# A change to a kernel

A Trainium2 kernel in Tile. Each change is traced through the code before it is run; then its result is given, and at the end why.

## The inputs

From the reference program:

~~~python
D_MODEL = 2048
BATCH = 1
SEQ = 128
DEPTH = 2
DEC_BATCH = 1
DEC_SEQ = 512
PAST_LEN = 256
GRID_W = 64
HEAD_DIM = 128
Q_BLOCK = 128
WINDOW = 128
ROPE_THETA = 10000.0
EPS = 1e-6
NEG_INF = -1e30
N_EVEN = (DEPTH + 1) // 2
N_ODD = DEPTH // 2
MIX_W = D_MODEL
HALF_W = MIX_W // 2
A_HEADS = HALF_W // HEAD_DIM
A_KV = A_HEADS // 4
A_GROUP = A_HEADS // A_KV
A_W = A_HEADS * HEAD_DIM
A_KV_W = A_KV * HEAD_DIM
B_W = HALF_W
C_HEADS = HALF_W // (2 * HEAD_DIM)
C_V_DIM = 2 * HEAD_DIM
C_QK_W = 2 * C_HEADS * HEAD_DIM
C_W = C_HEADS * C_V_DIM
D_HEADS = HALF_W // HEAD_DIM
D_KV = D_HEADS // 4
D_GROUP = D_HEADS // D_KV
D_W = D_HEADS * HEAD_DIM
D_KV_W = D_KV * HEAD_DIM
EVEN_SPLIT = (A_W, A_KV_W, A_KV_W, A_W, B_W, B_W, B_W, B_W)
ODD_SPLIT = (C_QK_W, C_QK_W, C_W, C_W, D_W, D_KV_W, D_KV_W, D_W)
EVEN_IN = sum(EVEN_SPLIT)
ODD_IN = sum(ODD_SPLIT)
kernel_name = 'hybrid_diffusion_prefix_trunk_step'
~~~

The reference program's inputs, by name, type and shape:

~~~text
x_prompt: float32 [1, 128, 2048]
x_sample: float32 [1, 512, 2048]
cache_a_k: float32 [1, 1, 2, 256, 128]
cache_a_v: float32 [1, 1, 2, 256, 128]
cache_c_k: float32 [1, 1, 2, 4, 256, 128]
cache_c_v: float32 [1, 1, 4, 256, 256]
cache_d_k: float32 [1, 1, 2, 256, 128]
cache_d_v: float32 [1, 1, 2, 256, 128]
c: float32 [1, 2048]
c_ctx: float32 [2048]
norm_g: float32 [2, 2048]
ada_w: float32 [2, 2048, 6144]
ada_b: float32 [2, 6144]
ev_w_in: float32 [1, 2048, 6656]
ev_w_out: float32 [1, 2048, 2048]
a_q_norm: float32 [1, 128]
a_k_norm: float32 [1, 128]
a_sink: float32 [1, 8]
b_conv: float32 [1, 3, 1024]
od_w_in: float32 [1, 2048, 6656]
od_w_out: float32 [1, 2048, 2048]
c_q_norm: float32 [1, 128]
c_k_norm: float32 [1, 128]
c_lambda: float32 [1, 4, 128]
c_out_norm: float32 [1, 256]
d_q_norm: float32 [1, 128]
d_k_norm: float32 [1, 128]
~~~

## The kernel

This version passes the check below. Parts that the changes do not touch are left out, as marked.

~~~python
import math
from contextlib import ExitStack
import ml_dtypes
import numpy as np
import concourse.bass as bass
import concourse.tile as tile
from concourse import mybir
from concourse._compat import with_exitstack
F32 = mybir.dt.float32
F32R = mybir.dt.float32r
BF16 = mybir.dt.bfloat16
AF = mybir.ActivationFunctionType
# ... lines 13 to 16 left out
P = 128
D = 2048
KT = D // P
NS = 512
NP = 128
NT = NS + NP
HALF = NT // 2
# ... lines 24 to 31 left out
OD = {n: o for n, o in zip(("cq", "ck", "cv", "cg", "dq", "dk", "dv", "dg"),
                           (0, 1024, 2048, 3072, 4096, 5120, 5376, 5632))}
P_BUFS = 4
W_BUFS = 4
TRANS = [0, 3, 4, 5]
GRACE = 3
RAW_AHEAD = 5
SPLIT_AHEAD = 3
# ... lines 40 to 53 stand in the diff
    pS = ctx.enter_context(tc.tile_pool(name="pS", bufs=1, space=PSUM))
    pT = ctx.enter_context(tc.tile_pool(name="pT", bufs=2, space=PSUM))
    def psT():
        return pT.tile([P, 512], F32, tag="T", name="T")
    def load_rows(dst, name):
        nc.sync.dma_start(dst, I[name][0].partition_broadcast(P))
    pools = {}
    def open_pool(name):
        pools[name] = tc.tile_pool(name=name, bufs=1, reuse_waits="tile")
        pools["cur"] = pools[name].__enter__()
    def close(name):
        pools.pop(name).__exit__(None, None, None)
# ... lines 66 to 68 left out
    sT = const.tile([P, KT, 32], F32, name="sT")
# ... lines 70 to 73 left out
    rows_a = wpool.tile([P, P], F32, tag="raw", name="rows_a")
    def x_load(b):
        src = I["x_sample"][0, b * P:(b + 1) * P, :] if b < 4 else I["x_prompt"][0]
        ts = []
        for g in range(2):
            ts.append(hpool.tile([P, 1024], F32, tag=f"h{15 - 2 * b - g}", name="xb"))
# ... lines 80 to 87 left out
    rows_b = wpool.tile([P, P], F32, tag="raw", name="rows_b")
# ... lines 89 to 96 left out
    th = wpool.tile([32, P], F32, tag="raw", name="th")
    A.activation(th, rows_a[0:32, :], AF.Tanh, scale=0.5)
    V.scalar_tensor_tensor(out=rows_a[0:32, :], in0=th, scalar=1.0, in1=rows_a[0:32, :],
                           op0=ALU.add, op1=ALU.mult)
# ... lines 101 to 129 left out
    def ada_on_pe(l, cb, h=0, n=4, spare=()):
        acc, m, wd = psT(), 2 if spare else 32 // n, n * P
        order, ws = list(range(KT)), []
# ... lines 133 to 159 left out
    def ada_on_dve(blocks, tags, parts=1, tie=lambda: None):
        wt, wd = tags[2:5], 512 // parts
        bufs = 3 if wt[0] == wt[1] else 1
        for l, cb in blocks:
# ... lines 164 to 196 left out
            ready.add((l, cb))
            yield
    ready = set()
    def need(l, n, fill):
        while (l, 8 + n // 4) not in ready:
            next(fill)
    def split(hi, lo, x):
        A.activation(hi, x, AF.Copy)
        V.tensor_sub(lo, x, hi)
    hs = {}
    def new_h(k):
# ... lines 208 to 216 stand in the diff
    def split_w(raw):
        wh = wpool.tile(raw.shape, F32R, tag="wh", name="wh")
        wl = wpool.tile(raw.shape, F32R, tag="wl", name="wl")
        split(wh, wl, raw)
        mark[0] = wl[:, 0, 0:1]
        return wh, wl
    HV = ((0, slice(0, HALF)), (1, slice(HALF, NT)))
    def proj_q(pp, part, qd, pos, halves=HV, alone=False, js=(0, 4)):
        wh, wl = part
        for half_i, sl in halves:
            ps = pp[half_i][:, 0:HALF]
            for j in range(*js):
                hi, lo = hs[qd * 4 + j]
                i = j - js[0]
                PE.matmul(ps, wh[:, i, :], hi[:, sl], start=(j == js[0] if alone else (pos == 0 and j == 0)), stop=False)
                PE.matmul(ps, wh[:, i, :], lo[:, sl], start=False, stop=False)
                PE.matmul(ps, wl[:, i, :], hi[:, sl], start=False, stop=(j == js[1] - 1 if alone else (pos == 3 and j == 3)))
    def new_pp(i):
        if i == 2:
            t = pS.tile([P, 1024], F32, tag="S", name="Sp")
            return t[:, 0:512], t[:, 512:1024]
        return tuple(pproj.tile([P, 512], F32, tag=f"p{h}{i}", name=f"p{h}") for h in "ab")
    prep, attn = [], []
    def advance(queue, n):
        for g in queue[:n]:
            if next(g, DONE) is DONE:
                queue.remove(g)
    def drain(queue):
        while queue:
            advance(queue, 1)
    credit, pace = [0.0], [0.0]
    def slot(fill=None, rate=0.0, steps=1.0):
        advance(prep, len(prep))
        pace[0] += steps
        while pace[0] >= 1.0:
            advance(attn, 1)
            pace[0] -= 1.0
        credit[0] += rate
        while credit[0] >= 1.0:
# ... lines 256 to 262 stand in the diff
            sums = {n: lead_pool.tile([P, NT], F32, name=f"sum{n}") for n in trans}
            held = [n for n in range(2 + len(trans)) if n not in trans]
            leads = [n for m in range(len(held) + 1) for n in trans[m:m + 1] + held[m:m + 1]]
            leads += trans[len(held) + 1:]
        else:
            leads, held, lp = list(range(min(3, len(jobs)) if make_h else 0)), [], None
        lead = len(leads)
        pps = {n: (sums[n][:, 0:HALF], sums[n][:, HALF:NT]) if n in trans
# ... lines 271 to 277 stand in the diff
            for hv in [HV[:1], HV[1:]] if by_half and pos == 0 else [HV]:
                for k in range(4 * qd + js[0], 4 * qd + js[1]):
                    make_h(k, hv) if by_half else make_h(k)
                for n in leads:
# ... lines 282 to 288 stand in the diff
                        for i, sl in HV:
                            if ui == 0:
                                A.copy(pps[n][i], pp[i][:, 0:HALF])
                            else:
                                V.tensor_add(pps[n][i], pps[n][i], pp[i][:, 0:HALF])
                        if summed:
# ... lines 295 to 301 stand in the diff
        raws, parts = {}, {}
        def run_ahead(t):
            for i in range(len(raws), min(t + RAW_AHEAD, len(quarters))):
                raws[i] = load_raw(w_ap, *quarters[i])
                j = len(parts)
                if j < t + SPLIT_AHEAD and j <= i:
                    parts[j] = split_w(raws[j])
            for j in range(len(parts), min(t + SPLIT_AHEAD, len(quarters))):
                parts[j] = split_w(raws[j])
        def begin(fn, pp):
            g = fn(pp)
            if g is not None:
                prep.append(g)
                advance(prep, 1)
        def settle():
            while pending:
                n = pending.pop(0)
                drain(prep)
# ... lines 320 to 322 left out
            drain(prep)
        pending = list(range(lead))
        if lead == len(jobs):
            def go_on():
# ... lines 327 to 339 left out
        for i in range(lead, len(jobs)):
# ... lines 341 to 362 left out
            drain(prep)
# ... lines 364 to 369 left out
    def run_pairs(cols, w_ap, mov, room, begin, part, done, tail):
# ... lines 371 to 411 left out
        ops, parts = {}, {}
        q1, z, u2, u4 = room
# ... lines 414 to 452 left out
        for i, (p, name) in enumerate(seq):
            ps, rows_ = pproj.tile([P, 512], F32, tag=f"p{'ab'[i % 2]}{i // 2 % 2}", name="pq")[:, 0:HALF], mov[MOV[name]]
            for h in range(2):
                wh, wl = parts[2 * i + h]
                for j in range(4):
                    hi, lo = rows_(4 * h + j)
# ... lines 459 to 477 left out
        s = ap.tile([P, NT], F32, tag="stg", name="stg", bufs=2)
        for i, sl in HV:
            A.copy(s[:, sl], pp[i][:, 0:HALF])
        return s
    def to_rows(src, sample):
        t = psT()
        for i, b in enumerate(range(4) if sample else (4,)):
# ... lines 485 to 488 left out
    def gate(ap, pp, dst):
        t = ap.tile([P, NT], F32, tag="stg", name="gt_t", bufs=2)
        for i, sl in HV:
            A.activation(t[:, sl], pp[i][:, 0:HALF], AF.Tanh, scale=0.5)
            V.scalar_tensor_tensor(out=dst[:, sl], in0=t[:, sl], scalar=1.0, in1=pp[i][:, 0:HALF],
                                   op0=ALU.add, op1=ALU.mult)
    def k_gen(ap, pp, tag, src, gain, new_out):
        raw = ap.tile([P, 2, P], F32, tag="ctxk", name="ctxk", bufs=1)
        nc.sync.dma_start(raw, src.rearrange("(c p) d -> p c d", p=P))
        x = stage(ap, pp)
# ... lines 499 to 505 stand in the diff
                A.activation(junk, t[:, i * P:(i + 1) * P], AF.Square, accum_out=ss[:, b:b + 1])
            if sample:
                V.tensor_mul(kg[:, 0:4, :], t.rearrange("p (b f) -> p b f", b=4),
# ... lines 509 to 511 left out
        r = small.tile([P, 5], F32, tag="r", name="r")
        V.tensor_scalar(ss, ss, 1.0 / P, EPS, ALU.mult, ALU.add)
# ... lines 514 to 516 left out
        m1 = ap.tile([P, 4, P], F32, tag="rp", name="m1", bufs=3)
        m2 = ap.tile([P, 4, P], F32, tag="rp", name="m2", bufs=3)
# ... lines 519 to 522 left out
        V.scalar_tensor_tensor(out=z[:, :, 0, :], in0=x[:, :, 1, :], scalar=-1.0, in1=sinR,
                               op0=ALU.mult, op1=ALU.mult)
# ... lines 525 to 528 left out
        drain(attn)
        hi, lo = (ap.tile([P, 896], F32R, tag=tag + t, name=tag + t) for t in "hl")
        st[tag] = (hi, lo)
# ... lines 532 to 539 left out
    def q_gen(ap, pp, tag, gain, then=None, wait=True):
        x = ap.tile([P, NT], F32, tag="stg", name="qx", bufs=2)
        sq = ap.tile([P, NT], F32, tag="stg", name="qsq", bufs=2)
        for i, sl in HV:
            A.activation(x[:, sl], pp[i][:, 0:HALF], AF.Copy, scale=gain)
            A.activation(sq[:, sl], pp[i][:, 0:HALF], AF.Square)
        sw = ap.tile([P, NS], F32, tag="rp", name="qsw", bufs=3)
# ... lines 547 to 549 left out
        m = ap.tile([P, NS], F32, tag="rp", name="qm", bufs=3)
# ... lines 551 to 554 left out
        for g, o in enumerate((0, 256, 384)):
            PE.matmul(ss[32 * g:32 * g + 32, 0:256], ones, sq[:, o:o + 256], start=True, stop=True,
                      tile_position=(0, 32 * g))
        sb = ap.tile([96, 256], F32, tag="qs", name="qs", bufs=1)
        A.copy(sb, ss[0:96, 0:256])
        if wait:
            yield
        t = psT()
        for j in range(2):
            PE.transpose(t[:, j * 96:(j + 1) * 96], sb[:, j * P:(j + 1) * P], ident[0:96, 0:96])
# ... lines 565 to 575 stand in the diff
        if then:
            attn.append(then())
    def ctx_v(ap, src, hi, lo, w):
        raw = ap.tile([P, 2, w], F32, tag="ctxv", name="ctxv", bufs=1)
        nc.sync.dma_start(raw, src.rearrange("(c p) d -> p c d", p=P))
        split(hi[:, 0:2, :], lo[:, 0:2, :], raw)
    def v_gen(ap, pp, src, new_out, w=P, j=0, then=None):
        x = stage(ap, pp)
        yield
        if j == 0:
            drain(attn)
            st["v"] = tuple(ap.tile([P, 7, w], F32R, tag=t, name=t) for t in ("vh", "vl"))
            ctx_v(ap, src, *st["v"], w)
        hi, lo = st["v"]
        cols = slice(j * P, (j + 1) * P)
# ... lines 591 to 599 left out
    def soft(ap, width, s, n, rsc, nsink=None, sink=None):
        nm = small.tile([P, 1], F32, tag="nm", name="nm")
        V.tensor_reduce(nm, s, axis=AX.X, op=ALU.max, negate=True)
# ... lines 603 to 606 left out
        p = ap.tile([P, width], F32, tag="P", name="p", bufs=P_BUFS)
# ... lines 608 to 616 left out
    def pt_group(ap, pieces):
# ... lines 618 to 621 left out
        hi = ap.tile([P, 512], F32R, tag="pth", name="pth", bufs=2)
        lo = ap.tile([P, 512], F32R, tag="ptl", name="ptl", bufs=2)
        split(hi[:, 0:n], lo[:, 0:n], t[:, 0:n])
        return hi, lo
    def scores(q, blk, k, segs, masks=()):
        s = pS.tile([P, 1024], F32, tag="S", name="S")
        bs = slice(blk * P, (blk + 1) * P)
        for dst, k0, n in segs:
            ms = [(m, o) for m, o in masks if dst <= o < dst + n]
            d, ks = s[:, dst:dst + n], slice(k0, k0 + n)
            PE.matmul(d, q[0][:, bs], k[0][:, ks], start=True, stop=False)
            PE.matmul(d, q[0][:, bs], k[1][:, ks], start=False, stop=False)
            PE.matmul(d, q[1][:, bs], k[0][:, ks], start=False, stop=not ms)
            for i, (m, o) in enumerate(ms):
                PE.matmul(s[:, o:o + P], identb, m, start=False, stop=(i == len(ms) - 1))
        return s
    PROMPT_SEGS = [(0, CTX + NS - P, 2 * P)]
    DENSE_SEGS = [(128, 0, 384), (512, 384, 384)]
    def blk_plan(blk, banded):
        if blk == 4:
            return PROMPT_SEGS, (), P, 2 * P, [6]
        if not banded:
            return DENSE_SEGS, (), 128, 896, [0, 1, 2, 3, 4, 5]
        lo_b, hi_b = max(0, blk - 1), min(3, blk + 1)
        nb = (hi_b - lo_b + 1) * P
        masks = []
        if blk > 0:
            masks.append((mask_lo, 512))
        if blk < 3:
# ... lines 651 to 659 stand in the diff
            last = len(plan(u)[4])
            for c0 in cs:
                if c0 < last:
                    pts[u, c0] = pt_group(ap, [p[:, c * P:(c + 1) * P] for c in range(c0, min(c0 + 2, last))
                                               for p in ps[u]])
        def weigh(u, cs):
            chunks = plan(u)[4]
            if u not in os:
                os[u] = psT()[:, 0:256]
            for c0 in cs:
                for i in range(c0, min(c0 + 2, len(chunks))):
                    c, js, pt = chunks[i], slice((i - c0) * 256, (i - c0) * 256 + 256), pts[u, c0]
                    PE.matmul(os[u], v[0][:, c, :], pt[0][:, js], start=(i == 0), stop=False)
                    PE.matmul(os[u], v[0][:, c, :], pt[1][:, js], start=False, stop=False)
                    PE.matmul(os[u], v[1][:, c, :], pt[0][:, js], start=False, stop=(i == len(chunks) - 1))
            if max(cs) + 2 >= len(chunks):
# ... lines 676 to 682 stand in the diff
            ps.setdefault(u, []).append(p)
        for u in range(6):
            if u >= 2 and len(plan(u - 2)[4]) > 4:
                weigh(u - 2, [4])
            if u < 5:
                score(u, 0)
            if u >= 1:
                groups(u - 1, [0, 2])
            yield
            if u < 5:
                score(u, 1)
            if u >= 1:
                weigh(u - 1, [0, 2])
                groups(u - 1, [4])
            if u < 5:
                yield
        done()
# ... lines 700 to 709 left out
    gains = {n: vec[:, 154 + i:155 + i] for i, n in enumerate(("a_q_norm", "c_q_norm", "d_q_norm"))}
    gains.update({n: gain_rows[:, i, :] for i, n in enumerate(("a_k_norm", "c_k_norm", "d_k_norm"))})
# ... lines 712 to 715 left out
    fill0 = ada_on_dve(ada_rest[:N_FILL0], ("acc0", "acc1", "adaw", "adaw", "adaw", "z"))
    fill1 = ada_on_dve(ada_rest[N_FILL0:], ("acc0", "acc1", "adaw", "adaw", "adaw", "adaw"), 2,
                       lambda: mark[-1])
    ydram = [dram.tile([P, NT], F32, name=f"yd{k}") for k in range(KT)]
# ... lines 720 to 726 stand in the diff
    def y_maker(tags, width, held=()):
        def make(k):
            if k in held:
                drain(attn)
                t = y[k]
            else:
                t = pools["cur"].tile([P, width], F32, tag=tags[k % len(tags)], name="yin", bufs=4 // len(tags))[:, 0:NT]
                nc.sync.dma_start(t, ydram[k])
            hi, lo = new_h(k)
            split(hi, lo, t)
# ... lines 737 to 741 left out
    def x_block(b, ts):
        s4 = small.tile([P, 2], F32, tag="s4", name="s4")
        for g in range(4):
# ... lines 745 to 750 left out
            if g % 2 == 0:
                junk = pS.tile([P, 1024], F32, tag="S", name="sqj")
                A.activation(junk, ts[g // 2], AF.Square, accum_out=s4[:, g // 2:g // 2 + 1])
        ss = small.tile([P, 1], F32, tag="nm", name="ssx")
        V.tensor_reduce(ss, s4, axis=AX.X, op=ALU.add)
# ... lines 756 to 776 left out
    def h0_maker(k):
        x = xT[k // 4][:, k % 4, :]
        t = h_t[k % 2]
        for sl, c in TOKS:
            V.scalar_tensor_tensor(out=t[:, sl], in0=x[:, sl], scalar=gsc[0][:, k, c:c + 1], in1=rows[:, sl],
                                   op0=ALU.mult, op1=ALU.mult)
        hi, lo = new_h(k)
        for sl, c in TOKS:
            A.activation(hi[:, sl], t[:, sl], AF.Identity, bias=mod[0][:, k, c:c + 1])
            V.scalar_tensor_tensor(out=lo[:, sl], in0=t[:, sl], scalar=mod[0][:, k, c:c + 1], in1=hi[:, sl],
                                   op0=ALU.add, op1=ALU.subtract)
        if k == KT - 1:
            nc.sync.dma_start(tables, I["k_tables"])
            V.tensor_scalar(nsink, sink, -1.0, None, ALU.mult)
    def keep(ui, n, pp):
        g = {(4, 0): 0, (4, 4): 1, (5, 0): 2, (5, 4): 3}.get((ui, n))
        if g is not None:
# ... lines 794 to 798 left out
    def k_job(tag, src, gain, new_out):
        return lambda pp: k_gen(pools["cur"], pp, tag, src, gains[gain], new_out)
    def v_job(src, new_out, *a):
        return lambda pp: v_gen(pools["cur"], pp, src, new_out, *a)
    def q_job(tag, gain, then=None):
        return lambda pp: q_gen(pools["cur"], pp, tag, gains[gain], then)
    def y_pair(i):
        t = pools["cur"].tile([P, 2, NT], F32, tag="y", name="y", bufs=2)
        y[i], y[i + 1] = t[:, 0, :], t[:, 1, :]
        return t
    gated = {}
    def gate_job(i):
        def f(pp):
            if i - i % 2 not in gated:
                gated[i - i % 2] = y_pair(i - i % 2)
            gate(pools["cur"], pp, y[i])
# ... lines 815 to 825 stand in the diff
                    A.copy(d, o)
            def done():
# ... lines 828 to 834 stand in the diff
            ap = pools["cur"]
            if i < 8 and not load:
                drain(attn)
            if load and i % 2 == 0:
                y_pair(i)
                for k in (i, i + 1):
                    nc.sync.dma_start(y[k], ydram[k])
            t = ap.tile([P, NT], F32, tag="stg", name="gt_t", bufs=2)
            g = ap.tile([P, NT], F32, tag="rp", name="gg", bufs=3)
            for j, sl in HV:
                A.activation(t[:, sl], pp[j][:, 0:HALF], AF.Tanh, scale=0.5)
                V.scalar_tensor_tensor(out=g[:, sl], in0=t[:, sl], scalar=1.0, in1=pp[j][:, 0:HALF],
                                       op0=ALU.add, op1=ALU.mult)
            V.tensor_mul(y[i], y[i], g)
            save_y(i)
        return f
# ... lines 851 to 853 left out
        def f(pp):
            ap = pools["cur"]
            z = ap.tile([P, 644], F32, tag="z", name="z", bufs=1)
            for c in (0, 513, 514, 643):
                V.memset(z[:, c:c + 1], 0.0)
            u = st["u"]
            V.tensor_mul(z[:, 1:1 + HALF], pp[0][:, 0:HALF], u[:, 0:HALF])
            V.tensor_mul(z[:, 1 + HALF:1 + NS], pp[1][:, 0:NS - HALF], u[:, HALF:NS])
            V.tensor_mul(z[:, 515:643], pp[1][:, NS - HALF:HALF], u[:, SPLIT])
            t = ap.tile([P, 642], F32, tag="rp", name="cv", bufs=3)
            V.tensor_scalar(t, z[:, 0:642], conv_w[:, 0, i:i + 1], None, ALU.mult)
            for j in (1, 2):
                V.scalar_tensor_tensor(out=t, in0=z[:, j:j + 642], scalar=conv_w[:, j, i:i + 1], in1=t,
                                       op0=ALU.mult, op1=ALU.add)
            st["cv"] = t
        return f
    def b_job(i):
        def f(pp):
            if i % 2 == 0:
                y_pair(8 + i)
            t, d = st["cv"], y[8 + i]
            V.tensor_mul(d[:, 0:HALF], pp[0][:, 0:HALF], t[:, 0:HALF])
            V.tensor_mul(d[:, HALF:NS], pp[1][:, 0:NS - HALF], t[:, HALF:NS])
            V.tensor_mul(d[:, SPLIT], pp[1][:, NS - HALF:HALF], t[:, 514:642])
        return f
    jobs = []
# ... lines 880 to 882 left out
    for i in range(4):
        kv, h = i // 2, 2 * i
# ... lines 885 to 896 left out
    run_tiles(jobs, I["ev_w_in"][0], h0_maker, fill0, FILL0, ada_group, trans=TRANS, grace=GRACE, cut=((0, 2), (2, 4)),
              summed=keep, led=even_start, lead_in=lambda: ada_on_pe(0, 0, 0, 2))
    drain(prep)
    for _ in fill0:
# ... lines 901 to 903 left out
    W_OUT = [I["ev_w_out"][0], I["od_w_out"][0]]
    T, t1 = [], []
    def big(tag, shape=(P, NT), dtype=F32, bufs=1):
        n = 6 * HALF if tag[0] == "T" else 8 * P
        return pools["cur"].tile([P, n], dtype, tag=tag, name=tag, bufs=bufs)
# ... lines 909 to 935 left out
    def res_load(l, n):
        st["xr", n] = pools["cur"].tile([P, NT], F32, tag="xr", name="xr", bufs=3)
        nc.sync.dma_start(st["xr", n], xdram[n] if l else x0dram[n // 4][:, n % 4 * NT:(n % 4 + 1) * NT])
    def res_sum(l, n, src, cs):
        xr = st["xr", n]
        for i, dsl, ssl, c in cs:
            V.scalar_tensor_tensor(out=xr[:, dsl], in0=src[:, ssl], scalar=hgt[l][:, n, c:c + 1],
                                   in1=xr[:, dsl], op0=ALU.mult, op1=ALU.add)
    def late_yin(k):
        t = pools["cur"].tile([P, NT], F32, tag="xr", name="yin", bufs=3)
        nc.sync.dma_start(t, ydram[k])
        split(*new_h(k), t)
    def half_of(k0, i):
        sl = HV[i][1]
        return lambda j: (hs[k0 + j][0][:, sl], hs[k0 + j][1][:, sl])
# ... lines 951 to 957 stand in the diff
            while len(raws) < min(t + 4, len(quarters)):
                raws.append(load_raw(w, *quarters[len(raws)]))
            while len(parts) < min(t + SPLIT_AHEAD, len(quarters)):
                parts.append(split_w(raws[len(parts)]))
        run_ahead(0)
        go_on()
        for n in range(3, n0):
            pp, t = new_pp((n - 3) % 2), 4 * (n - 3)
            for hv in ([HV] if n < n0 - 1 else [HV[1:], HV[:1]]):
                for qd in range(4):
                    proj_q(pp, parts[t + qd], qd, qd, hv)
                    run_ahead(min(t + qd + 1, len(quarters) - 3))
                    advance(attn, 1 if len(hv) == 2 else 2)
                    go_on()
                if len(hv) == 1 and hv[0][0]:
                    drain(attn)
                    for j in range(8):
                        hi, lo = hs[j]
                        split(hi[:, HALF:NT], lo[:, HALF:NT], t1[j])
            while n == n0 - 1 and go_on():
                pass
            drain(prep)
            g = job(n)(pp)
            if g is not None:
                prep.append(g)
                advance(prep, 1)
        run_pairs([(cols[n], cols[n + 1]) for n in range(n0, len(cols), 2)], w,
# ... lines 985 to 991 stand in the diff
                res_load(l, n)
                for i in range(2):
                    res_sum(l, n, pp[i], CS[:1] if i == 0 else CS[1:])
                yield
                finish(n)
            return f
        def later(n):
            yield
            finish(n)
        def begin(p):
            for t in range(2):
                res_load(l, n0 + 2 * p + t)
        def part(p, t, h, src):
            res_sum(l, n0 + 2 * p + t, src, CS[1:] if h else CS[:1])
        seen = set()
        def done(p, t, h, src):
            n = n0 + 2 * p + t
            part(p, t, h, src)
            if n >= KT - 2:
                last(t, h)
# ... lines 1012 to 1018 stand in the diff
            return make_y0(k)
        if k == 8:
            close("even")
            open_pool("mid")
            st["acc"] = pools["cur"].tile([P, NT], F32, name="acc")
            st["sq"] = pools["cur"].tile([P, NT], F32, name="sq")
            attn.append(forms(ydram))
        late_yin(k)
    def squares(n, sl=slice(0, NT)):
        if n == 0:
            A.activation(st["acc"], st["xr", n], AF.Square)
        else:
            A.activation(st["sq"][:, sl], st["xr", n][:, sl], AF.Square)
# ... lines 1032 to 1035 left out
    def x1_last(t, h):
        n, sl = KT - 2 + t, HV[h][1]
# ... lines 1038 to 1042 left out
        if h:
            drain(prep)
    def norm_half(n, h):
        sl = HV[h][1]
# ... lines 1047 to 1076 left out
    def h1_maker(k, hv):
# ... lines 1078 to 1090 left out
        hi, lo = hs[k]
        toks = TOKS if len(hv) == 2 else (((0, slice(0, HALF), 0, 0),), CS[1:])[hv[0][0]]
        toks = [(x[-3], x[-1]) if len(x) == 4 else x for x in toks]
        for sl, c in toks:
# ... lines 1095 to 1097 left out
        sl = slice(toks[0][0].start, toks[-1][0].stop)
# ... lines 1099 to 1101 left out
    def odd_start():
        ap = pools["cur"]
        lam4 = ap.tile([P, 4, P], F32, tag="rp", name="lam4", bufs=3)
        nc.sync.dma_start(lam4, I["c_lambda"][0].rearrange("a d -> (a d)").partition_broadcast(P)
                          .rearrange("p (a d) -> p a d", a=4))
        lp = ap.tile([P, 2, P], F32, tag="rp", name="lp", bufs=3)
        V.tensor_mul(lp, lam4[:, 0:4:2, :], lam4[:, 1:4:2, :])
        ls = small.tile([P, 2], F32, tag="ls", name="ls", bufs=1)
        V.tensor_reduce(ls, lp, axis=AX.X, op=ALU.add)
        le = small.tile([P, 2], F32, tag="le", name="le", bufs=1)
        A.activation(le, ls, AF.Exp)
        V.tensor_sub(nlam, le[:, 1:2], le[:, 0:1])
        V.tensor_scalar(nlam, nlam, -LAM_INIT, None, ALU.add)
        con = ap.tile([P, 2 * P], F32, name="con")
        st["con"] = con
        nc.sync.dma_start(con, I["c_out_norm"][0].partition_broadcast(P))
# ... lines 1118 to 1135 stand in the diff
            pp, rr, ll = zip(*maps)
            maps.clear()
            w = small.tile([P, 1], F32, tag="w", name="w")
            V.scalar_tensor_tensor(out=w, in0=ll[0], scalar=nlam, in1=rr[1], op0=ALU.mult, op1=ALU.mult)
            V.scalar_tensor_tensor(out=pp[0][:, 0:n], in0=pp[1][:, 0:n], scalar=w, in1=pp[0][:, 0:n],
                                   op0=ALU.mult, op1=ALU.add)
# ... lines 1142 to 1146 left out
        def weigh(u):
            chunks = blk_plan(u, False)[4]
            last = len(chunks) - 1
            o = psT()[:, 0:256]
            for i, c in enumerate(chunks):
                ph, pl = (x[:, (i % 4) * P:(i % 4) * P + P] for x in pts[u][i // 4])
                PE.matmul(o, ph, v[0][:, c, :], start=(i == 0), stop=False)
                PE.matmul(o, ph, v[1][:, c, :], start=False, stop=False)
                PE.matmul(o, pl, v[0][:, c, :], start=False, stop=(i == last))
# ... lines 1156 to 1162 stand in the diff
            G.tensor_tensor(rn, ssq, half[:, 0:1], op=ALU.pow)
            V.scalar_tensor_tensor(out=on, in0=on, scalar=rn, in1=st["con"], op0=ALU.mult, op1=ALU.mult)
            ons[u] = on
        def out(u):
            x = psT()
# ... lines 1168 to 1177 stand in the diff
            if u < 5:
                score(u, 0)
            if 1 <= u < 6:
                groups(u - 1)
            if u < 6:
                yield
            if u < 5:
                score(u, 1)
            if 1 <= u < 6:
                weigh(u - 1)
# ... lines 1188 to 1195 stand in the diff
        return lambda t, sl, src: (
            A.activation(st[t][:, sl], src, AF.Tanh, scale=0.5),
            V.scalar_tensor_tensor(out=g[:, sl], in0=st[t][:, sl], scalar=1.0, in1=src, op0=ALU.add, op1=ALU.mult),
            nc.gpsimd.dma_start(gdram[FRONT[n]], g) if (n in half_done) else half_done.add(n))
    half_done, outs = set(), {}
    def front_job(n):
        def f(pp):
            put = gate_out(n)
            for i, sl in HV:
                put(("sq", "acc")[i], sl, pp[i][:, 0:HALF])
# ... lines 1206 to 1209 left out
    def front_done(p, t, h, src):
        outs[t](("sq", "acc")[t], HV[h][1], src)
    def front_tail(name):
        if name == "P6":
            for g in range(3):
                t, ks = big("w8", bufs=4), range(3 * g, min(3 * g + 3, 8))
                for i, k in enumerate(ks):
                    nc.sync.dma_start(t[:, i * HALF:(i + 1) * HALF], hdram[k][:, HALF:NT])
                for i, k in enumerate(ks):
                    hi, lo = hs[k]
                    split(hi[:, HALF:NT], lo[:, HALF:NT], t[:, i * HALF:(i + 1) * HALF])
    project(I["od_w_in"][0], [(OD["cg"] + i * P) if i < 8 else OD["dg"] + (i - 8) * P for i in FRONT], N_FRONT, h1_maker,
            front_job, front_begin, None, front_done, front_tail, by_half=True)
    nc.sync.dma_start(tables, I["k_tables"])
    close("mid")
# ... lines 1225 to 1261 stand in the diff
        if k == 4:
            for _ in fill1:
                pass
            drain(attn)
# ... lines 1266 to 1272 stand in the diff
            nc.sync.dma_start(t, ydram[k])
            split(*new_h(k), t)
    def rows_out(n):
        xr = st["xr", n]
        ot = pools["cur"].tile([P, 5, P], F32, tag="ot", name="ot", bufs=2)
        A.copy(ot[:, 0:4, :], to_rows(cols_of(xr), True).rearrange("p (b f) -> p b f", b=4))
        A.copy(ot[:, 4, :], to_rows(cols_of(xr), False))
        nc.gpsimd.dma_start(O["y_sample"][0, :, n * P:(n + 1) * P].rearrange("(b p) d -> p b d", p=P), ot[:, 0:4, :])
        nc.gpsimd.dma_start(O["y_prompt"][0, :, n * P:(n + 1) * P], ot[:, 4, :])
    def rows_later(n):
        yield
        rows_out(n)
    def rows_last(t, h):
        n = KT - 2 + t
        if t:
            if h == 0:
                prep.append(rows_later(n))
            return
        if h == 0:
            st["ot"] = pools["cur"].tile([P, 5, P], F32, tag="ot", name="ot", bufs=2)
        xr, ot, tr, bs = st["xr", n], st["ot"], psT(), (2, 3, 4) if h else (0, 1)
        for i, b in enumerate(bs):
            PE.transpose(tr[:, i * P:(i + 1) * P], xr[:, b * P:(b + 1) * P], ident)
        A.copy(ot[:, bs[0]:bs[0] + 2, :], tr[:, 0:2 * P].rearrange("p (b f) -> p b f", b=2))
        nc.sync.dma_start(O["y_sample"][0, bs[0] * P:(bs[0] + 2) * P, n * P:(n + 1) * P]
                          .rearrange("(b p) d -> p b d", p=P), ot[:, bs[0]:bs[0] + 2, :])
# ... lines 1299 to 1305 stand in the diff
        "b_conv", "od_w_in", "od_w_out", "c_q_norm", "c_k_norm", "c_lambda", "c_out_norm", "d_q_norm", "d_k_norm"]
_OUTS = {"y_prompt": (1, 128, 2048), "y_sample": (1, 512, 2048),
         "new_a_k": (1, 1, 2, 128, 128), "new_a_v": (1, 1, 2, 128, 128),
         "new_c_k": (1, 1, 2, 4, 128, 128), "new_c_v": (1, 1, 4, 128, 256),
         "new_d_k": (1, 1, 2, 128, 128), "new_d_v": (1, 1, 2, 128, 128)}
def _shape_constants():
# ... lines 1312 to 1316 left out
    def cols(a, sign):
# ... lines 1318 to 1320 left out
    tables = np.concatenate([rows(np.cos(ang)), rows(np.sin(ang)), cols(np.cos(ang), 1), cols(np.sin(ang), -1)], axis=1)
    band = np.stack([np.where(j < i, -1e30, 0.0), np.where(j > i, -1e30, 0.0), np.eye(P)], axis=1)
    return {"k_ident": np.eye(P, dtype=np.float32), "k_tables": np.ascontiguousarray(tables),
            "k_band": np.ascontiguousarray(band.astype(ml_dtypes.bfloat16))}
# ... lines 1325 to 1331 stand in the diff
    for name, a in data.items():
        arrays[f"in_{name}"] = a
        I[name] = nc.dram_tensor(f"in_{name}", a.shape, mybir.dt.from_np(a.dtype), kind="ExternalInput").ap()
    for name, shape in _OUTS.items():
        O[name] = nc.dram_tensor(f"out_{name}", shape, F32, kind="ExternalOutput").ap()
    with tile.TileContext(nc) as tc:
        trunk_kernel(tc, I, O)
    r = _run(nc, [arrays], core_ids=[0])
    return tuple(r.results[0][f"out_{name}"] for name in _OUTS)
~~~

## The check

Each version is built for the chip and then run in the instruction-level simulator with its race detector on. The run must end, and the outputs must be finite and agree with the reference within bounds. A version can fail by a data race, a semaphore race, a deadlock, NaN or inf, wrong values, a read of memory that it has not written, or a refusal by the build. The simulator fills memory that was never written with NaN and refuses most reads of bytes that still belong to an earlier tile. Tile gives a tile its slot at its first write; tiles of one tag take their slots in the order in which the code first writes them, while other ready work may be reordered; a deadlock over slots is found when the kernel is built. The race detector takes semaphore waits and drains, with what follows from them, as order. Queue order serves between TensorE's matmuls and transposes, except in the row-tile case below; on another engine it does not order a compute instruction's write after an earlier compute instruction's read, whatever the distance. It also counts as data races, when nothing orders them, two engines on one PSUM bank and 32-partition quadrant, reads included; two matmuls from different row tiles of one tiling mode into one bank and quadrant; and two Pool instructions in which different Q7 cores both read or both write the same 16 partitions, the cores being counted from each operand's start partition. A wait on an engine's compute instruction covers its earlier compute instructions. Most reads of SBUF or PSUM bytes last written under another tensor's name are refused, padding included.

## Change 1, to the kernel above

~~~diff
--- before.py
+++ after.py
@@ -40,14 +40,14 @@
 N_FILL0 = 12
 FILL0 = 1.2
 FILL1 = 1.0
-FILL1_FROM = 4
+FILL1_FROM = 16
 @with_exitstack
 def trunk_kernel(ctx: ExitStack, tc: tile.TileContext, I: dict, O: dict):
     nc = tc.nc
     V, A, PE, G = nc.vector, nc.scalar, nc.tensor, nc.gpsimd
     const = ctx.enter_context(tc.tile_pool(name="const", bufs=1))
     hpool = ctx.enter_context(tc.tile_pool(name="h", bufs=1))
-    wpool = ctx.enter_context(tc.tile_pool(name="w", bufs=W_BUFS))
+    wpool = ctx.enter_context(tc.tile_pool(name="w", bufs=3))
     small = ctx.enter_context(tc.tile_pool(name="small", bufs=4))
     dram = ctx.enter_context(tc.tile_pool(name="scratch", bufs=1, space=DRAM))
     pproj = ctx.enter_context(tc.tile_pool(name="pproj", bufs=1, space=PSUM))
@@ -208,9 +208,9 @@
         t = hpool.tile([P, 2, NT], F32R, tag=f"h{k}", name=f"h{k}")
         hs[k] = t[:, 0, :], t[:, 1, :]
         return hs[k]
-    def load_raw(w_ap, col, qd, js=(0, 4)):
+    def load_raw(w_ap, col, qd, js=(0, 4), queue=None):
         raw = wpool.tile([P, js[1] - js[0], P], F32, tag="raw", name="raw")
-        nc.sync.dma_start(raw, w_ap[(qd * 4 + js[0]) * P:(qd * 4 + js[1]) * P, col:col + P]
+        (queue or nc.sync).dma_start(raw, w_ap[(qd * 4 + js[0]) * P:(qd * 4 + js[1]) * P, col:col + P]
                           .rearrange("(k p) n -> p k n", p=P))
         return raw
     mark = [None]
@@ -256,7 +256,7 @@
             next(fill, None)
             credit[0] -= 1.0
     def run_tiles(jobs, w_ap, make_h, fill=None, rate=0.0, ahead=None, order=(0, 1, 2, 3), before=None,
-                  last=None, by_half=False, trans=[], grace=0, cut=None, summed=None, led=None, fill_from=0, lead_in=None, steps=lambda i: 1.0):
+                  last=None, by_half=False, trans=[], grace=0, cut=None, summed=None, led=None, fill_from=0, lead_in=None, steps=lambda i: 1.0, lead_steps=(1, 1, 1, 1)):
         if trans:
             lp = tc.tile_pool(name="lead", bufs=1, side="right")
             lead_pool = lp.__enter__()
@@ -271,7 +271,8 @@
                else new_pp(1 + held.index(n) if trans else n) for n in leads}
         units = [(pos, qd, js) for pos, qd in enumerate(order) for js in (cut if cut and pos in (0, 3) else [(0, 4)])]
         for ui, (pos, qd, js) in enumerate(units if leads else ()):
-            raws = {n: load_raw(w_ap, jobs[n][0], qd, js) for n in leads[:W_BUFS]}
+            queue = nc.gpsimd if trans and ui else None
+            raws = {n: load_raw(w_ap, jobs[n][0], qd, js, queue) for n in leads[:W_BUFS]}
             if ui == 0 and lead_in:
                 lead_in()
             parts = {n: split_w(raws[n]) for n in raws}
@@ -282,7 +283,7 @@
                     if ahead and n == leads[1] and ui + 1 < len(units):
                         ahead(*units[ui + 1][1:])
                     if n not in parts:
-                        parts[n] = split_w(load_raw(w_ap, jobs[n][0], qd, js))
+                        parts[n] = split_w(load_raw(w_ap, jobs[n][0], qd, js, nc.gpsimd if trans else None))
                     if n in trans:
                         pp = new_pp(0)
                         proj_q(pp, parts[n], qd, pos, alone=True, js=js)
@@ -295,7 +296,8 @@
                             summed(ui, n, pps[n])
                     else:
                         proj_q(pps[n], parts[n], qd, pos, hv, js=js)
-                    advance(attn, 1)
+                    for _ in range(lead_steps[pos]):
+                        advance(attn, 1)
         if led:
             led()
         quarters = [(col, qd) for col, _ in jobs[lead:] for qd in range(4)]
@@ -499,7 +501,7 @@
         yield
         ss = small.tile([P, 5], F32, tag="ss", name="ss")
         kg = ap.tile([P, 5, P], F32, tag="rp", name="kg", bufs=3)
-        junk = ap.tile([P, P], F32, tag="junk", name="junk", bufs=1)
+        junk = ap.tile([P, P * st["sets"]], F32, tag="junk", name="junk", bufs=1)[:, 0:P]
         for sample in (True, False):
             t = to_rows(cols_of(x), sample)
             for i, b in enumerate(range(4) if sample else (4,)):
@@ -565,11 +567,12 @@
         u = small.tile([P, 6], F32, tag="ss", name="u")
         V.tensor_scalar(u.rearrange("p (j g) -> p j g", j=2),
                         t[:, 0:192].rearrange("p (j g x) -> p j g x", j=2, g=3)[:, :, :, 0], P * EPS, None, ALU.add)
-        drain(attn)
-        r6 = small.tile([P, 6], F32, tag="r" + tag, name="r" + tag, bufs=1)
+        while len(attn) >= st["sets"]:
+            advance(attn, 1)
+        r6 = small.tile([P, 6], F32, tag="r" + tag, name="r" + tag, bufs=2)
         G.tensor_tensor(r6, u, half[:, 0:6], op=ALU.pow)
         r = [r6[:, c:c + 1] for c in (0, 3, 1, 4, 5)]
-        hi, lo = (ap.tile([P, NT], F32R, tag=tag + t, name=tag + t) for t in "hl")
+        hi, lo = (ap.tile([P, NT], F32R, tag=tag + t, name=tag + t, bufs=st["sets"]) for t in "hl")
         split(hi[:, 0:NS], lo[:, 0:NS], m)
         split(hi[:, SPLIT], lo[:, SPLIT], x[:, SPLIT])
         st[tag] = (hi, lo, r)
@@ -651,9 +654,9 @@
             masks.append((mask_hi, 512 + (blk + 1 - lo_b) * P))
         return ([(256, 0, CTX), (512, CTX + lo_b * P, nb)], masks, 256, 512 + nb,
                 [0, 1] + [2 + b for b in range(lo_b, hi_b + 1)])
-    def pair_gen(ap, width, k, banded, emit, done, sinks):
-        v = st["v"]
+    def pair_gen(ap, width, k, v, qs, banded, begin, emit, done, sinks):
         ps, pts, os = {}, {}, {}
+        begin()
         def plan(u):
             return blk_plan(u, banded)
         def groups(u, cs):
@@ -676,7 +679,7 @@
                 emit(u, os.pop(u))
         def score(u, j):
             segs, masks, lo, hi, _ = plan(u)
-            q = st[f"q{j}"]
+            q = qs[j]
             s = scores(q, u, k, segs, masks)
             p, rl, _ = soft(ap, width, s[:, lo:hi], hi - lo, q[2][u], *sinks[j])
             V.tensor_scalar(p[:, 0:hi - lo], p[:, 0:hi - lo], rl, None, ALU.mult)
@@ -720,7 +723,7 @@
     x0dram = [dram.tile([P, 4 * NT + 1], F32, name=f"x0d{g}") for g in range(4)]
     xdram, hdram, gdram = ([dram.tile([P, NT], F32, name=f"{n}{k}") for k in range(KT)] for n in ("xd", "hd", "gd"))
     y = [None] * KT
-    st = {}
+    st = {"sets": 1}
     def save_y(*ks):
         for k in ks:
             nc.gpsimd.dma_start(ydram[k], y[k])
@@ -815,11 +818,13 @@
         return f
     def pair_then(width, kk, i, banded, gated):
         def then():
-            if not banded:
-                gated[i] = gates_back(i)
-            t = gated[i] if i in gated else y_pair(i)
+            t = []
+            def begin():
+                if not banded:
+                    gated[i] = gates_back(i)
+                t.append(gated[i] if i in gated else y_pair(i))
             def emit(blk, o):
-                d, o = t[:, :, blk * P:(blk + 1) * P], o.rearrange("p (j q) -> p j q", j=2)
+                d, o = t[0][:, :, blk * P:(blk + 1) * P], o.rearrange("p (j q) -> p j q", j=2)
                 if i in gated:
                     V.tensor_mul(d, o, d)
                 else:
@@ -828,7 +833,7 @@
                 if i in gated:
                     save_y(i, i + 1)
             sinks = [(nsink[:, j:j + 1], sink[:, j:j + 1]) if banded else () for j in (i, i + 1)]
-            return pair_gen(pools["cur"], width, st[kk], banded, emit, done, sinks)
+            return pair_gen(pools["cur"], width, st[kk], st["v"], (st["q0"], st["q1"]), banded, begin, emit, done, sinks)
         return then
     def late_gate_job(i, load=False):
         def f(pp):
@@ -951,7 +956,7 @@
     def form_of(i):
         return lambda j: (T[j][:, 0, i * HALF:(i + 1) * HALF], T[j][:, 1, i * HALF:(i + 1) * HALF])
     def project(w, cols, n0, maker, job, begin, part, done, tail, **kw):
-        go_on = run_tiles([(cols[n], job(n)) for n in range(3)], w, maker, order=(0, 2, 1, 3), **kw)
+        go_on = run_tiles([(cols[n], job(n)) for n in range(3)], w, maker, **{"order": (0, 2, 1, 3), **kw})
         quarters = [(cols[n], qd) for n in range(3, n0) for qd in range(4)]
         raws, parts = [], []
         def run_ahead(t):
@@ -985,7 +990,7 @@
                   {"B11": half_of(0, 0), "T1": half_of(0, 1), "B21": half_of(8, 0), "B22": half_of(8, 1),
                    "T2": form_of(0), "T3": form_of(1), "T4": form_of(2)}, room, begin, part, done, tail)
         drain(prep)
-    def project_out(l, maker, finish, last, tail):
+    def project_out(l, maker, finish, last, tail, **kw):
         n0 = N_SINGLE[l]
         def job(n):
             def f(pp):
@@ -1012,7 +1017,7 @@
             elif n in seen:
                 prep.append(later(n))
             seen.add(n)
-        project(W_OUT[l], [n * P for n in range(KT)], n0, maker, job, begin, part, done, tail)
+        project(W_OUT[l], [n * P for n in range(KT)], n0, maker, job, begin, part, done, tail, **kw)
     make_y0 = y_maker(("q0h", "q0l", "q1h", "q1l"), NT)
     def y0_maker(k):
         if k < 4:
@@ -1118,18 +1123,17 @@
         V.tensor_scalar(con, con, 1.0 - LAM_INIT, None, ALU.mult)
     def diff_then(h):
         def then():
-            return diff_gen(pools["cur"], h, gates_back(2 * h))
+            return diff_gen(pools["cur"], h, st["v"], [(st[f"k{m}"], st[f"q{m}"]) for m in range(2)])
         return then
-    def diff_gen(ap, h, gt):
-        v = st["v"]
-        t = y_pair(2 * h) if gt is None else gt
+    def diff_gen(ap, h, v, kq):
+        t = gates_back(2 * h)
         ps, pts, ons, rls = {}, {}, {}, {}
         maps = []
         def score(u, m):
             segs, masks, lo, hi, _ = blk_plan(u, False)
             n = hi - lo
-            q = st[f"q{m}"]
-            s = scores(q, u, st[f"k{m}"], segs)
+            k, q = kq[m]
+            s = scores(q, u, k, segs)
             maps.append(soft(ap, 768, s[:, lo:hi], n, q[2][u]))
             if m == 0:
                 return
@@ -1156,7 +1160,7 @@
             on = ap.tile([P, 256], F32, tag="on", name="on", bufs=2)
             V.tensor_scalar(on, o, rls[u], None, ALU.mult)
             ssq = small.tile([P, 1], F32, tag="ssq", name="ssq")
-            junk = ap.tile([P, 256], F32, tag="junk2", name="junk2")
+            junk = ap.tile([P, 256], F32, tag="junk", name="junk")
             A.activation(junk, on, AF.Square, accum_out=ssq)
             V.tensor_scalar(ssq, ssq, 1.0 / 256, EPS, ALU.mult, ALU.add)
             rn = small.tile([P, 1], F32, tag="rn", name="rn")
@@ -1168,10 +1172,7 @@
             for j in range(2):
                 PE.transpose(x[:, j * P:(j + 1) * P], ons[u][:, j * P:(j + 1) * P], ident)
             d, x = t[:, :, u * P:(u + 1) * P], x[:, 0:256].rearrange("p (j q) -> p j q", j=2)
-            if gt is None:
-                A.copy(d, x)
-            else:
-                V.tensor_mul(d, x, d)
+            V.tensor_mul(d, x, d)
         for u in range(7):
             if u >= 2:
                 out(u - 2)
@@ -1188,8 +1189,7 @@
             if u < 6:
                 yield
         save_y(2 * h, 2 * h + 1)
-    heads = (3, 0, 1, 2)
-    FRONT = [i for i in range(KT) if i // 2 != heads[0]]
+    FRONT = list(range(KT))
     N_FRONT = 6
     def gate_out(n):
         g = pools["cur"].tile([P, NT], F32, tag="xr", name="g", bufs=3)
@@ -1225,37 +1225,32 @@
     open_pool("odd")
     odd_start()
     def gates_back(i):
-        if i not in FRONT:
-            return None
         t = y_pair(i)
         for j in range(2):
             nc.sync.dma_start(t[:, j, :], gdram[i + j])
         return t
     gated.clear()
+    st["sets"] = 2
     jobs = []
-    for n, h in enumerate(heads):
+    for n in range(4):
+        kv, h = n // 2, 2 * n
+        then = pair_then(768, f"k{kv}", 8 + h, False, gated)
+        jobs.append((OD["dq"] + h * P, q_job("q0", "d_q_norm")))
+        jobs.append((OD["dq"] + (h + 1) * P, q_job("q1", "d_q_norm", then if n % 2 else None)))
+        if n % 2 == 0:
+            jobs.append((OD["dk"] + kv * P, k_job(f"k{kv}", I["cache_d_k"][0, 0, kv], "d_k_norm", O["new_d_k"][0, 0, kv])))
+            jobs.append((OD["dv"] + kv * P, v_job(I["cache_d_v"][0, 0, kv], O["new_d_v"][0, 0, kv], P, 0, then)))
+    for h in range(4):
+        for m in range(2):
+            jobs.append((OD["cq"] + (m * 4 + h) * P, q_job(f"q{m}", "c_q_norm")))
         for m in range(2):
             jobs.append((OD["ck"] + (m * 4 + h) * P,
                          k_job(f"k{m}", I["cache_c_k"][0, 0, m, h], "c_k_norm", O["new_c_k"][0, 0, m, h])))
-            jobs.append((OD["cq"] + (m * 4 + h) * P, q_job(f"q{m}", "c_q_norm")))
         for j in range(2):
             jobs.append((OD["cv"] + h * 256 + j * P,
                          v_job(I["cache_c_v"][0, 0, h], O["new_c_v"][0, 0, h][:, j * P:(j + 1) * P], 256, j,
                                diff_then(h) if j else None)))
-    brisk = set()
-    for n in range(4):
-        kv, h = n // 2, 2 * n
-        if n % 2 == 0:
-            jobs.append((OD["dk"] + kv * P, k_job(f"k{kv}", I["cache_d_k"][0, 0, kv], "d_k_norm", O["new_d_k"][0, 0, kv])))
-            jobs.append((OD["dv"] + kv * P, v_job(I["cache_d_v"][0, 0, kv], O["new_d_v"][0, 0, kv])))
-        jobs.append((OD["dq"] + h * P, q_job("q0", "d_q_norm")))
-        jobs.append((OD["dq"] + (h + 1) * P, q_job("q1", "d_q_norm", pair_then(768, f"k{kv}", 8 + h, False, gated))))
-        if n % 2 == 0:
-            brisk |= {len(jobs), len(jobs) + 1}
-    for j in range(2):
-        jobs.append((OD["cg"] + heads[0] * 256 + j * P, late_gate_job(2 * heads[0] + j, True)))
-    run_tiles(jobs, I["od_w_in"][0], None, fill1, FILL1, fill_from=FILL1_FROM,
-              steps=lambda i: 1.5 if i in brisk else 1.0)
+    run_tiles(jobs, I["od_w_in"][0], None, fill1, FILL1, fill_from=FILL1_FROM)
     drain(prep)
     advance(attn, 1)
     def y1_maker(k):
@@ -1266,7 +1261,7 @@
             close("odd")
             open_pool("fin")
             attn.append(forms(ydram))
-        if k % 8 >= 4:
+        if 4 <= k < 8:
             late_yin(k)
         else:
             t = pools["cur"].tile([P, 768], F32, tag="P", name="yin", bufs=P_BUFS)[:, 0:NT]
@@ -1299,7 +1294,7 @@
         if h:
             V.tensor_copy(ot[:, 4, :], tr[:, 2 * P:3 * P])
             nc.scalar.dma_start(O["y_prompt"][0, :, n * P:(n + 1) * P], ot[:, 4, :])
-    project_out(1, y1_maker, rows_out, rows_last, lambda name: None)
+    project_out(1, y1_maker, rows_out, rows_last, lambda name: None, order=(0, 2, 3, 1), lead_steps=(2, 1, 1, 1))
     close("fin")
 _INS = ["x_prompt", "x_sample", "cache_a_k", "cache_a_v", "cache_c_k", "cache_c_v", "cache_d_k", "cache_d_v",
         "c", "c_ctx", "norm_g", "ada_w", "ada_b", "ev_w_in", "ev_w_out", "a_q_norm", "a_k_norm", "a_sink",
@@ -1325,7 +1320,7 @@
 def kernel(**inputs):
     import concourse.bacc as _bacc
     from concourse.bass_utils import run_bass_kernel_spmd as _run
-    nc = _bacc.Bacc("TRN2", target_bir_lowering=False, num_devices=1, dynamic_dma_scratch_size=8192)
+    nc = _bacc.Bacc("TRN2", target_bir_lowering=False, num_devices=1, dynamic_dma_scratch_size=4096)
     arrays, I, O = {}, {}, {}
     data = {n: np.ascontiguousarray(inputs[n]) for n in _INS}
     data.update(_shape_constants())
~~~

### Trace

1. The diff in order.
 - `FILL1_FROM` goes 4 to 16 and `wpool` goes to `bufs=3` (tags raw, wh, wl), while `W_BUFS` stays 4.
 - `load_raw` gains `queue`; the first run of leads loads on gpsimd after unit 0, and for leads 4 and 5.
 - `lead_steps` repeats `advance(attn, 1)`.
 - `junk` becomes `[P, P * st["sets"]]`, shared with the former `junk2`.
 - `q_gen` keeps up to sets−1 attention generators pending; q tiles get `bufs=st["sets"]` and r6 gets `bufs=2`.
 - `pair_gen` and `diff_gen` receive k, v and q as arguments and take their y tile at the first step.
 - `project` takes an order override.
 - `FRONT` is all 16 gates; the odd jobs are reordered (d pairs first, then c heads).
 - `y1_maker` uses `late_yin` for k 4..7 only; the last projection runs in order (0, 2, 3, 1).
 - The DMA scratch goes 8192 to 4096.

2. Three slots against four loads. `raws = {n: load_raw(...) for n in leads[:W_BUFS]}` still asks for four raw tiles. With TRANS = [0,3,4,5], held = [1,2] and leads = [0,1,3,2,4,5]. Raws 0, 1 and 3 take the slots; the raw for lead 2 needs raw 0 released, that is after `split_w(raws[0])`, traced later. That split needs raw 0 and a wh/wl slot only, so nothing in it waits on the fourth load. Other ready work may pass a blocked first write, so this order gives no cycle over raw.

3. The same for wh and wl. Splits of leads 0, 1 and 3 fill three slots; the fourth waits for lead 0's last matmul in `proj_q(pp, parts[n], qd, pos, alone=True, js=js)`. Those matmuls need `make_h` tiles, PSUM and part 0. `h0_maker` uses h tags, not wpool. Could the fourth split, on ScalarE, block `h0_maker`'s ScalarE work for ever? Only if it were placed first while lacking a slot; Tile gives the slot at the first write and may place the ready activations ahead. Leads 4 and 5 then load after earlier raws have been split.

4. `by_half` runs use the parts twice at pos 0: all leads for the first half, then all for the second. Without `trans` there are three leads, so three slots hold them all. It does not have four leads.

5. The run-ahead loops. At t = 0: load 0/split 0, load 1/split 1, load 2/split 2, loads 3 and 4. Unsplit raws: two. At t = 1: load 5, split 3; three unsplit at most. Parts live are t, t+1, t+2, which is three. In `project`, four raws load before the first split; step 2 covers it. Parts reach t+2, and part t+3 is made only after `proj_q` of part t. The loads inside `run_pairs` and the tags inside `ada_on_pe` are left out; not decided here. The early `rows_a`, `rows_b` and `th` are three raw tiles, which fit.

6. Space in the odd pool, per partition. Four q tags gain a second 640×4 = 2560-byte slot: +10240. junk 512 plus junk2 1024 become one of 1024: −512. wpool loses 3 × 4·128·4 = 6144. The scratch loses 4096 if its unit is bytes per partition, as the carveout is described. r6 adds 32 padded bytes for each of two tags: +64. Sum: 10240 − 512 − 6144 − 4096 + 64 = −448. The passing layout fits with room added, which also explains the figure 3.

7. Two sets of q. Sets is 1 in the even part, and `while len(attn) >= 1` equals the old drain. In the odd part: pair 0 uses set A, appended at its v job. Pair 1's q0 sees one pending generator and takes set B; its q1 appends generator 1. Pair 2's q0 wants set A: if generators 0 and 1 are both pending, the loop advances the front until generator 0 ends; if only one is pending it is generator 1. So all reads of A are traced before A is written again. Pair 2's `k_gen` then meets `drain(attn)`. Pair 3 takes B; c head 0 takes A under the same rule. r6 has two slots in step with this.

8. Could a pending generator pick up a newer q? `pair_gen(pools["cur"], width, st[kk], st["v"], (st["q0"], st["q1"]), ...)` evaluates its arguments when `then()` is called, and `diff_gen` gets `[(st[f"k{m}"], st[f"q{m}"]) ...]` likewise. For even n the order q0, q1, k, v sets all four before v's `then`. k and v have one slot, and both `k_gen` and `v_gen` drain before their new tiles. The names bind to the right tiles.

9. y tiles, bufs=2. `begin()` runs at the first step, so only the front generator takes a pair; two waiting generators hold none before they start. `gated[i] = gates_back(i)` precedes `emit`, which tests `i in gated`; `done` saves. In the even part the y pair is taken a step later than before; if a gate pair already exists in `gated`, it is used. The even job list is left out, but for i < 8 `late_gate_job` drains `attn` before it uses y.

10. Gates. With 16 entries and n0 = 6, `range(6, 16, 2)` gives five pairs against four, with columns up to dg + 7·128. `gdram` has 16 tensors, each stored by `gate_out` after its second half, so gates 6 and 7 are written before `gates_back` reads them. `diff_gen` therefore always multiplies, and the dropped copy branch is dead.

11. The last projection. Order (0,2,3,1) makes k 0–3, 8–15, then 4–7. Pending at its start is head 3, which saves y 6 and 7. Heads 0–2 were drained by later `k_gen` calls, and the d pairs likewise, so `ydram` 0–3 and 8–15 are written first. At k = 4 `drain(attn)` finishes head 3, then odd closes and fin opens. k 12–15 now run before that, in the odd pool, with tag "P" [P,768], which exists there; 4–7 use `late_yin` in fin. The condition `4 <= k < 8` matches. Matmul start and stop go by pos, so banks open and close correctly. `forms` starts one unit later than before, but `project` has `drain(attn)` ahead of the t1 split, so it ends before that.

12. Tag P: yin tiles interleave with the head's p tiles. At most about three p tiles are live and each yin is split at once, so four slots serve in code order.

13. The gpsimd loads: per partition at most four 512-byte runs, so at most 512 write runs over 16 engines, 32 each plus completion. The existing `y_sample` store on gpsimd has the same shape. Whether 4096 bytes of ring suffice for several in flight, the Trainium skill does not say exactly; a ring that fills would stall, not cycle, because the raw data is input. No dtype cast or PSUM operand is involved.

14. `mark[0]` is always the newest wl, so the fill's tie reads a live tile even with three slots. fill1 is emptied at k = 4, before `hgt[1]` is used.

15. Weighing: no fault is found. The riskiest access is the fourth raw and wh tile in three slots, closed by the split of raw 0 and the matmuls of part 0 depending on neither; next is the q reuse, closed by `while len(attn) >= st["sets"]`. The residue is the unseen `run_pairs` loads, where a deadlock over raw is the possible failure. The forecast is a pass.

Verdict before the run: it passes the check (chance of passing: 77 in 100).

### Result

The version deadlocked.

~~~text
DeadlockException: Deadlock detected!
Tile S_24311 (needed by I-24312, InstMatmult from kernel.py::635) is waiting for a slot of tag 'S' (without tag= or offset=, a tile's tag is its name) of pool 'pS' (bufs=1); all of that tag's slots are held by Sp_24070.
Tile wh_24629 (needed by I-24631, InstActivation from kernel.py::204) is waiting for a slot of tag 'wh' (without tag= or offset=, a tile's tag is its name) of pool 'w' (bufs=3); all of that tag's slots are held by wh_24398, wh_24402, wh_24406.
Tile raw_24762 (needed by I-24763, InstDMACopy from kernel.py::213) is waiting for a slot of tag 'raw' (without tag= or offset=, a tile's tag is its name) of pool 'w' (bufs=3); all of that tag's slots are held by raw_24623, raw_24625, raw_24627.
If the tiles on a line above must be live at the same time, raise bufs= for their tag or give some of them another tag.
  line 1332, in kernel: with tile.TileContext(nc) as tc:
~~~

## Trying a fix

S_24311, a score tile, waits for pS's only slot, held by Sp_24070, the third lead's accumulator from `new_pp(2)`. The wh and raw lines are later parts queued behind it. The change puts c head 3 last, so its generator enters the last projection fresh. One `advance(attn, 1)` plus twice two steps precede lead 2's first matmul: five of its ten scores. The sixth needs S, Sp stays until all units are summed, and the sum needs y 6 and 7 from that generator. Before, the two late gate jobs likely supplied the missing steps. `lead_steps=(2, 1, 1, 1)` is too small: 1 + 2s must reach 10, so s is 5. Raising it keeps the new job order and the interleaving with leads 0 and 1; a second S slot would exceed PSUM's eight banks.

~~~diff
--- before.py
+++ after.py
@@ -1295,5 +1295,5 @@
             V.tensor_copy(ot[:, 4, :], tr[:, 2 * P:3 * P])
             nc.scalar.dma_start(O["y_prompt"][0, :, n * P:(n + 1) * P], ot[:, 4, :])
-    project_out(1, y1_maker, rows_out, rows_last, lambda name: None, order=(0, 2, 3, 1), lead_steps=(2, 1, 1, 1))
+    project_out(1, y1_maker, rows_out, rows_last, lambda name: None, order=(0, 2, 3, 1), lead_steps=(5, 1, 1, 1))
     close("fin")
 _INS = ["x_prompt", "x_sample", "cache_a_k", "cache_a_v", "cache_c_k", "cache_c_v", "cache_d_k", "cache_d_v",
~~~

Eleven steps now come before the first write of the Sp tile, and the tenth step writes the last score, so no S tile is asked for while Sp is held. The thirteenth step, during lead 2, saves y 6 and 7. P keeps its four slots and no space is added. What remains is what the deadlock may have hidden: raw loads of the left-out `run_pairs` code in three slots, and the halved DMA scratch. A pass is more likely than not. Chance of passing: 77 in 100.

The patched version passed the check.

The run bears out that enough steps before lead 2 open the circle, though not the exact count, and it clears the three-slot pool and the smaller scratch, together; the patched version was not run on a chip. It cures the fault, but head 3 likely ends within the first unit, so its overlap with the later units is given up. A `drain(attn)` before `project_out` would also serve, with more order. When `v_gen` appends head 3 is left out, so "five of its ten scores" is likely, not shown.

## Why change 1 failed

Tile gives a slot at the first write, and a later tile of a tag waits for an earlier one's release when all of that tag's slots are held. With one slot, a generator's last score must be written before an accumulator of that tag opens, if that accumulator can be finished only with what the generator gives after that score. A fourth wpool slot would not open this circle.

On a chip. The build stops while the instructions are being ordered, so no program exists and nothing reaches a chip.

The trace in hindsight. No step set tag 'S' against `new_pp(2)`. Step 11 went wrong: "At k = 4 `drain(attn)` finishes head 3, then odd closes and fin opens." It took trace order for executability and never asked which PSUM slot head 3's `scores` would need while Sp was open. Step 1 named `lead_steps`, but no step counted it against the generator's ten scores. The printed `bufs=1` on `pS`, the `tag="S"` lines in `new_pp` and `scores` and the lone `advance(attn, 1)` were enough to raise the question.

Step 15's "no fault is found" and its forecast of a pass were wrong. It put the leftover risk on raw in `run_pairs`; the patched version passed with those loads unchanged, so that risk did not come true. Step 12's "about three p tiles" was not counted.

Step 5 undercounted the parts in `project`, where `N_FRONT = 6` makes n 3 to 5 single columns: the last one runs `[HV[1:], HV[:1]]`, so part t is used again after part t+3 is made, which is four parts against three slots in code order. The second half's matmuls on part t do not depend on part t+3, and the patched version passed with three slots.

Step 6's sum, −448, recounts correctly given its assumption about the scratch unit. The runs showed no second fault.

To carry over. When jobs are reordered so that an attention generator is still pending at a projection, check every tag of which that generator still has tiles to write against the tiles the projection holds open. If those tiles can fill all the tag's slots, ask whether their release needs the generator's own output.
